# A change to a kernel

A Trainium2 kernel in Tile. Each change is traced through the code before it is run; then its result is given, and at the end why.

## The inputs

From the reference program:

~~~python
D_MODEL = 1024
BATCH = 1
SEQ = 256
DEPTH = 2
N_MIXERS = 2
N_POOL_GROUPS = 4
POOL_GROUP = D_MODEL // N_POOL_GROUPS
POOL_WINDOWS = (2, 4, 8, 16)
N_HEADS = 16
QK_NOPE = 64
QK_ROPE = 32
V_HEAD = 64
Q_LORA = D_MODEL // 4
KV_LORA = D_MODEL // 8
ROPE_THETA = 10000.0
D_FF = 11 * D_MODEL // 4
Q_BLOCK = 128
EPS = 1e-6
N_MOD = 9
N_POOL_LAYERS = (DEPTH + 1) // 2
N_MLA_LAYERS = DEPTH // 2
ATTN_SCALE = (QK_NOPE + QK_ROPE) ** -0.5
DEPTH_2 = 1
CONV_DIM = 512
CONV_WIDTH = 3
NSA_HEADS = 8
NSA_KV_GROUPS = 2
NSA_HPG = NSA_HEADS // NSA_KV_GROUPS
NSA_HEAD_DIM = 64
NSA_DIM = NSA_HEADS * NSA_HEAD_DIM
CMP_LEN = 32
CMP_STRIDE = 16
CMP_HIDDEN = 256
SLC_LEN = 64
SLC_TOPN = 8
SLC_FORCE_BONUS = 1e6
WINDOW = 512
NSA_QBLOCK = 64
GDN_HEADS = 4
GDN_HEAD_DIM = 128
GDN_DIM = GDN_HEADS * GDN_HEAD_DIM
GDN_CONV = 4
GDN_CHUNK = 64
N_BRANCH = 3
BRANCH_DIM = 512
D_IN = 3 * CONV_DIM + NSA_DIM + 6 * NSA_KV_GROUPS * NSA_HEAD_DIM + 3 * NSA_HEADS + 4 * GDN_DIM + 2 * GDN_HEADS
def setup_inputs(seed=0):
    out = dict(first_inputs(seed))
    for name, value in second_inputs(seed + 1).items():
        if name != "x":
            out[name + "_2"] = value
    return out
def setup_inputs(seed=0):
    import zlib
    import numpy as np
    out = dict(_drawn_inputs(seed))
    spreads = {}
    factors = {'pool_b': 3.349,
     'mla_q_norm': 4.126,
     'norm_mix_2': 5.455,
     'nsa_qk_gain_2': 57.127,
     'cmp_pe_2': 64.0,
     'gdn_a_log_2': 3.159,
     'gdn_out_gain_2': 64.0,
     'b_gate_2': 24.499,
     'norm_ffn_2': 19.041,
     'b_router_group_2': 26.766,
     'b_router_expert_2': 57.524,
     'cmp_w1_2': 3.42,
     'cmp_w2_2': 3.11}
    for name, (base, spread) in spreads.items():
        noise = np.random.default_rng([zlib.crc32(name.encode()), seed]).standard_normal(out[name].shape)
        drawn = base * np.exp(spread * noise) if base else spread * noise
        out[name] = __import__('jax').numpy.asarray(drawn.astype(out[name].dtype))
    for name, factor in factors.items():
        out[name] = (out[name] * factor).astype(out[name].dtype)
    return out
~~~

## The kernel

This version passes the check below. Parts that the changes do not touch are left out, as marked.

~~~python
import math
from contextlib import ExitStack, contextmanager
import numpy as np
import concourse.bass as bass
import concourse.tile as tile
from concourse import mybir
F32 = mybir.dt.float32
F32R = mybir.dt.float32r
I32 = mybir.dt.int32
AF = mybir.ActivationFunctionType
OP = mybir.AluOpType
AX = mybir.AxisListType
PSUM = bass.MemoryType.PSUM
S, D, FF = 256, 1024, 2816
KT = D // 128
EPS = 1e-6
class Core:
# ... lines 18 to 30 left out
    def pool(self, ctx, name, bufs=1, **kw):
        return ctx.enter_context(self.tc.tile_pool(name=name, bufs=bufs, reuse_waits="tile", **kw))
    def ring(self, ctx, tag, raw, split, side=None):
        pool = self.pool(ctx, "ring" + tag, side=side)
        for use, n in (("raw", raw), ("whi", split), ("wlo", split)):
            if n:
                self.rings[use].append((pool, n))
                self.turn[use] = 0
        ctx.callback(self.unring, pool)
    def unring(self, pool):
        for use in self.rings:
            self.rings[use] = [z for z in self.rings[use] if z[0] is not pool]
            self.turn[use] = 0
    def slot(self, use):
        which = sorted(((j + 0.5) / n + 1e-6 * i, i) for i, (_, n) in enumerate(self.rings[use]) for j in range(n))
        pool, n = self.rings[use][which[self.turn[use] % len(which)][1]]
        self.turn[use] += 1
        shape, dt = ([128, 2048], F32) if use == "raw" else ([128, 1024], F32R)
        return pool.tile(shape, dt, name=use, tag=use, bufs=n)
    def banks(self, ctx, tag, **n):
        self.nbank = n
        self.ps = ctx.enter_context(self.tc.tile_pool(name="ps" + tag, bufs=1, space=PSUM, reuse_waits="tile"))
    def bank(self, use):
        return self.ps.tile([128, 512], F32, name=use, tag=use, bufs=self.nbank[use])
    def acc(self):
        return self.bank("mm")
    def tp(self):
        return self.bank("tp")
    def small(self, n, name):
        return self.work.tile([128, n], F32, name=name, tag="small", bufs=24)
# ... lines 61 to 75 left out
        raw = self.slot("raw")
# ... lines 77 to 79 left out
    def weight(self, src, shape, raw=None):
        raw = self.load(src, shape) if raw is None else raw.rearrange("p (a b) -> p a b", a=shape[0])
# ... lines 82 to 92 left out
        mm = self.nc.tensor.matmul
        mm(out, xh, wh, start=start, stop=False)
        mm(out, xh, wl, start=False, stop=False)
        mm(out, xl, wh, start=False, stop=stop)
# ... lines 97 to 99 left out
    def vectors(self, name, parts):
# ... lines 101 to 104 left out
        at, sl = 0, []
# ... lines 106 to 110 left out
        t = self.tp()
# ... lines 112 to 115 left out
class Ada:
# ... lines 117 to 131 left out
        self.at = 0
# ... lines 133 to 146 left out
    def piece(self, l, s, v, j):
# ... lines 148 to 150 left out
        raw = k.ada.tile([128, 2, D], F32, name="araw", tag="araw", bufs=2)
        nc.sync.dma_start(raw, a["ada_w"][l].rearrange("(p j) n -> p j n", j=8)[:, 2 * j:2 * j + 2, vec * D:(vec + 1) * D])
        if j == 0:
            self.acc = k.ada.tile([128, D], F32, name="aacc", bufs=2)
        for i in range(2):
            c = self.c[:, 2 * j + i:2 * j + i + 1]
            if j == 0 and i == 0:
                nc.vector.tensor_scalar_mul(self.acc, raw[:, i, :], c)
            else:
                nc.vector.scalar_tensor_tensor(self.acc, raw[:, i, :], c, self.acc, op0=OP.mult, op1=OP.add)
        if j < 3:
            return
        if v < 2:
            p = k.tp()
            for m in range(KT):
                nc.tensor.matmul(p[:, m:m + 1], self.acc[:, m * 128:(m + 1) * 128], k.ones[:, 0:1], start=True, stop=True)
# ... lines 167 to 171 left out
        else:
            b = k.ada.tile([1, D], F32, name="brow", bufs=1)
            nc.sync.dma_start(b, a["ada_b"][l:l + 1, vec * D:(vec + 1) * D])
            nc.vector.tensor_add(self.acc[0:1, :], self.acc[0:1, :], b)
            r = k.ada.tile([128, D], F32, name="modg")
            nc.sync.dma_start(r, a["norm_g"][l, 2 * s + 1:2 * s + 2, :].partition_broadcast(128))
            for h in range(2):
                p = k.tp()
                nc.tensor.matmul(p, k.ones, self.acc[:, h * 512:(h + 1) * 512], start=True, stop=True)
# ... lines 181 to 183 left out
def norm_t(k, x):
    nc = k.nc
    y = k.work.tile([128, D], F32, name="y", bufs=2)
# ... lines 187 to 191 left out
def modulate(k, t, y, A, B, into=None):
# ... lines 193 to 198 left out
    for q in range(2):
        p = k.tp()
        h = k.work.tile([128, 4, 128], F32, name="hfull", tag="silu")
# ... lines 202 to 215 left out
def residual(k, x, halves, G, weight):
    nc = k.nc
    ss = k.small(2, "ss2")
    us = [k.work.tile([128, 512], F32, name="res_u", tag="silu") for h in range(2)]
# ... lines 220 to 229 left out
def ffn(k, ada, x, l, s, which):
    nc, a = k.nc, k.a
    w_in = a["ffn_w_in"][l, which].rearrange("(k p) f -> p k f", p=128)
# ... lines 233 to 248 left out
    def load(i):
        kind, c, g, k0, nk, w = pieces[i]
        if kind == "in":
            f0 = g * FF + c * 512
            loaded[i] = k.weight(w_in[:, k0:k0 + nk, f0:f0 + w], (nk, w))
        else:
            loaded[i] = k.weight(w_out[:, k0:k0 + 2, :], (2, D))
    def step(t, i):
# ... lines 257 to 259 left out
        if kind == "in":
# ... lines 261 to 263 left out
            if k0 == 0:
                st[g] = k.acc()
# ... lines 266 to 268 left out
            if k0 + nk == KT and g == 1:
                sl = k.work.tile([128, 512], F32, name="silu", bufs=2)
                nc.scalar.activation(sl[:, :w], st[0][:, :w], AF.Silu)
                nc.vector.tensor_mul(sl[:, :w], sl[:, :w], st[1][:, :w])
                p = k.tp()
# ... lines 274 to 278 left out
        else:
            if k0 == 0:
                st["o"] = [k.acc(), k.acc()]
# ... lines 282 to 302 left out
def pool(k, ada, x):
# ... lines 304 to 306 left out
    G = ada.need(0, 1, 2)
# ... lines 308 to 313 left out
    for m in range(KT):
        p = k.acc()
# ... lines 316 to 323 left out
    for t in range(2):
        halves = []
        for h in range(2):
            p = k.acc()
# ... lines 328 to 353 left out
def mla(k, ada, x):
    nc, a = k.nc, k.a
    A, B = ada.need(1, 1, 1), ada.need(1, 1, 0)
    G = ada.need(1, 1, 2)
# ... lines 358 to 363 left out
    w_in = a["mla_w_in"][0].rearrange("(k p) f -> p k f", p=128)
    ws = [k.weight(w_in[:, 4 * q:4 * q + 4, :], (4, 416)) for q in range(2)]
    cT = [k.mix.tile([128, 3, S], F32R, name=f"cT{z}") for z in "hl"]
    kr = k.mix.tile([128, S], F32, name="kr")
    for t in range(2):
        p = k.acc()
# ... lines 370 to 380 left out
        q = k.tp()
# ... lines 382 to 393 left out
    for t in range(2):
        for h in range(2):
            p = k.acc()
# ... lines 397 to 400 left out
    o = [k.work.tile([128, 16, 64], F32, name=f"o{t}", tag="y") for t in range(2)]
    den = [k.mix.tile([128, 16], F32, name=f"den{t}") for t in range(2)]
    wq, qT, kT = {}, {}, {}
    def keys(c):
# ... lines 405 to 409 left out
        for h in range(2):
            p = k.acc()
# ... lines 412 to 417 left out
    def queries(c, t):
        sl = slice(t * 128, (t + 1) * 128)
        p = k.acc()
# ... lines 421 to 429 left out
    def queries_t(c, t, qr):
        sl = slice(t * 128, (t + 1) * 128)
        pt = k.tp()
# ... lines 433 to 435 left out
    def scores(c, t, h):
        sl = slice(t * 128, (t + 1) * 128)
        p = k.bank("sc")
# ... lines 439 to 447 left out
    def turn(e):
        pt = k.tp()
# ... lines 450 to 454 left out
    def values(c, t, h, eT):
        po = k.bank("po")
        for i in range(2):
            hd = 4 * c + 2 * h + i
            for j in range(2):
                z = (2 * i + j) * 128
                nc.tensor.matmul(po[:, i * 64:(i + 1) * 64], eT[:, z:z + 128], v[:, j, hd * 64:hd * 64 + 64], start=j == 0, stop=j == 1)
        hd = 4 * c + 2 * h
        r = k.small(2, "rden")
        nc.vector.reciprocal(r, den[t][:, hd:hd + 2])
        nc.vector.tensor_mul(o[t][:, hd:hd + 2, :], po[:, :128].rearrange("p (i d) -> p i d", i=2),
                             r.rearrange("p (i o) -> p i o", o=1).to_broadcast([128, 2, 64]))
    keys(0)
    qr = [queries(0, t) for t in range(2)]
    for t in range(2):
        queries_t(0, t, qr[t])
    units = [(c, t, h) for c in range(4) for t in range(2) for h in range(2)]
    E_, T_ = {}, {}
    for n in range(len(units) + 2):
        if n < len(units):
            E_[n] = scores(*units[n])
            c, t, h = units[n]
            if c < 3:
                i = n % 4
                if i == 0:
                    keys(c + 1)
                elif i == 3:
                    queries_t(c + 1, 0, qr[0])
                    queries_t(c + 1, 1, qr[1])
                else:
                    qr[i - 1] = queries(c + 1, i - 1)
        if 1 <= n <= len(units):
            T_[n - 1] = turn(E_.pop(n - 1))
        if n >= 2:
            values(*units[n - 2], T_.pop(n - 2))
    w_o = a["mla_w_o"][0].rearrange("(k p) n -> p k n", p=128)
    oT = []
    for t in range(2):
        oh = k.mix.tile([128, KT, 128], F32R, name=f"oh{t}", tag=f"hh{t}")
        ol = k.mix.tile([128, KT, 128], F32R, name=f"ol{t}", tag=f"hl{t}")
        of = o[t].rearrange("p h d -> p (h d)")
        for q in range(2):
            p = k.tp()
            for i in range(4):
                nc.tensor.transpose(p[:, i * 128:(i + 1) * 128], of[:, (4 * q + i) * 128:(4 * q + i + 1) * 128], k.ident)
            k.split(oh[:, 4 * q:4 * q + 4, :], ol[:, 4 * q:4 * q + 4, :], p.rearrange("p (a b) -> p a b", a=4))
        oT.append((oh, ol))
    out = [[k.acc(), k.acc()] for t in range(2)]
    for m in range(KT):
        if m % 2 == 0:
            ws = k.weight(w_o[:, m:m + 2, :], (2, D))
        wh, wl = ws[m % 2]
        for t in range(2):
            for h in range(2):
                cl = slice(h * 512, (h + 1) * 512)
# ... lines 510 to 515 stand in the diff
def mid(v, n):
    return v.rearrange("p (o m) -> p o m", o=1).to_broadcast([v.shape[0], n, v.shape[1]])
class Hybrid:
    def __init__(self, k, x, moe):
        self.k, self.x, self.moe = k, x, moe
        nc, a = k.nc, k.a
        self.w_in = a["w_in_2"][0].rearrange("(k p) f -> p k f", p=128)
        vt, sl = k.vectors("v2", [
            a["norm_mix_2"].rearrange("o (m p) -> (o m) p", p=128),
            a["b_gate_2"].rearrange("o (m p) -> (o m) p", p=128),
            a["conv_a_w_2"].rearrange("o j (m p) -> (o j m) p", p=128),
            a["gdn_conv_w_2"].rearrange("o j (m p) -> (o j m) p", p=128),
        ])
        self.nmix, self.bg, self.cva, self.cvg = (vt[:, z] for z in sl)
        self.norm()
    def con(self, name, shape):
        t = self.p.tile(shape, F32, name=name)
        self.k.nc.scalar.dma_start(t, self.k.a[name])
        return t
    def row(self, name, src, n):
        t = self.p.tile([128, n], F32, name=name)
        self.k.nc.scalar.dma_start(t, src.partition_broadcast(128))
        return t
    def norm(self):
        k = self.k
# ... lines 541 to 550 stand in the diff
                k.mm3(p[:, j * S:(j + 1) * S], wh[:, j * 128:(j + 1) * 128], wl[:, j * 128:(j + 1) * 128],
                      self.h[0][:, m, :], self.h[1][:, m, :], m == 0, m == KT - 1)
        return p
    def tok(self, c0, n):
        k = self.k
        ps = [k.acc(), k.acc()]
        for q in range(2):
            ws = k.weight(self.w_in[:, 4 * q:4 * q + 4, c0:c0 + n], (4, n))
            for t in range(2):
                sl = slice(t * 128, (t + 1) * 128)
                for i in range(4):
                    m = 4 * q + i
                    k.mm3(ps[t][:, :n], self.h[0][:, m, sl], self.h[1][:, m, sl], *ws[i], m == 0, m == KT - 1)
        return ps
    def conv(self, out, src, w, j0, width, blocks):
        nc = self.k.nc
        nc.vector.tensor_scalar_mul(out, src, w[:, (width - 1) * blocks + j0:(width - 1) * blocks + j0 + 1])
        for d in range(1, width):
            c = (width - 1 - d) * blocks + j0
            nc.vector.scalar_tensor_tensor(out[:, d:], src[:, :S - d], w[:, c:c + 1], out[:, d:], op0=OP.mult, op1=OP.add)
    def l2(self, ss, n, eps_n, mul=1.0):
        return self.k.rms(ss, eps_n, mul, cols=n)
    def gdn_in(self):
        k = self.k
        nc, a = k.nc, k.a
        self.qkv = self.p.tile([128, 12, S], F32, name="qkv")
        for b in (4, 6, 8, 10, 0, 2):
            p = self.feat(self.w_in, 2840 + b * 128)
            for j in range(2):
                self.conv(self.qkv[:, b + j, :], p[:, j * S:(j + 1) * S], self.cvg, b + j, 4, 12)
            z = self.qkv[:, b:b + 2, :]
            nc.scalar.activation(z, z, AF.Silu)
        self.sz = [self.p.tile([128, 512], F32, name=f"sz{t}") for t in range(2)]
        self.beta = self.p.tile([128, 2, 4], F32, name="beta")
        self.g = self.p.tile([128, 2, 4], F32, name="g")
        u = self.p.tile([128, 2, 4], F32, name="ua")
        p0 = self.tok(4376, 260)
        for t in range(2):
            nc.scalar.activation(self.sz[t][:, :260], p0[t][:, :260], AF.Silu)
        p1 = self.tok(4636, 260)
        al = self.row("a_log", a["gdn_a_log_2"], 4)
        dt = self.row("dt_bias", a["gdn_dt_bias_2"], 4)
        for t in range(2):
            nc.scalar.activation(self.sz[t][:, 260:], p1[t][:, :252], AF.Silu)
            nc.vector.tensor_add(u[:, t, :], p1[t][:, 256:260], dt)
            nc.scalar.activation(self.beta[:, t, :], p1[t][:, 252:256], AF.Sigmoid)
        ea = self.p.tile([128, 4], F32, name="ea")
        nc.scalar.activation(ea, al, AF.Exp)
        m = self.p.tile([128, 2, 4], F32, name="um")
        nc.vector.scalar_tensor_tensor(m, u, -1.0, u, op0=OP.mult, op1=OP.max)
        e = self.p.tile([128, 2, 4], F32, name="ue")
        nc.scalar.activation(e, m, AF.Exp, scale=-1.0)
        d = self.p.tile([128, 2, 4], F32, name="ud")
        nc.vector.tensor_scalar_add(d, e, 2.0)
        nc.vector.reciprocal(d, d)
        nc.vector.tensor_mul(e, e, d)
# ... lines 607 to 623 left out
    def gp(self):
        return self.k.bank("gp").rearrange("p (h d) -> p h d", h=4)
# ... lines 626 to 628 left out
    def gdn_prep(self, t):
        k = self.k
        nc = k.nc
        mm, tr = nc.tensor.matmul, nc.tensor.transpose
# ... lines 633 to 635 left out
        p = self.gp()
# ... lines 637 to 642 left out
        p = self.gp()
# ... lines 644 to 650 left out
        pk = self.gp()
        self.four(lambda h: tr(pk[:, h, :], q[:, 4 + h, sl], k.ident))
        sq = k.work.tile([128, 4, 128], F32, name="gsq", tag="junk", bufs=1)
# ... lines 654 to 656 left out
        sq2 = k.work.tile([128, 4, 128], F32, name="gsq2", tag="y")
        nc.scalar.activation(sq2, q[:, 0:4, sl], AF.Square)
        p = self.gp()
# ... lines 660 to 672 left out
        p = self.gp()
# ... lines 674 to 676 left out
        p = self.gp()
# ... lines 678 to 680 left out
        p = self.gp()
# ... lines 682 to 687 left out
        p = self.gp()
# ... lines 689 to 691 left out
        p = self.gp()
        self.four(lambda h: mm(p[:, h, :], knT[:, h, :], q[:, h, sl], start=True, stop=True))
        at = self.g4("attnT", "attnT")
# ... lines 695 to 697 left out
        for i in range(1, 6):
            C = self.g4("C", "gc")
            nc.gpsimd.tensor_mul(C, MT, mid(self.lev[:, i, :], 4))
            p = self.gp()
# ... lines 702 to 704 left out
            p1 = self.gp()
            self.four(lambda h: mm(p1[:, h, :], W[:, h, :], X[:, h, :], start=True, stop=True))
            X2 = self.g4("X")
            if i < 5:
                p2 = self.gp()
# ... lines 710 to 716 left out
        pv = self.gp()
# ... lines 718 to 720 left out
        p = self.gp()
        self.four(lambda h: mm(p[:, h, :], X[:, h, :], vb[:, h, :], start=True, stop=True))
        u = self.g4("u", "u")
        nc.scalar.copy(u, p)
        p = self.gp()
        self.four(lambda h: mm(p[:, h, :], ke[:, h, :], X[:, h, :], start=True, stop=True))
        wT = self.g4("wT", "wT")
        nc.scalar.copy(wT, p)
        return dict(er=er, kd=kd, at=at, qd=qd, u=u, wT=wT, rq=rq)
    def gdn_scan(self, t, d):
        k = self.k
        nc = k.nc
        mm = nc.tensor.matmul
        o = self.g4("o")
        for j in range(2):
            r = slice(64 * j, 64 * j + 64)
            first, last = t == 0 and j == 0, t == 1 and j == 1
            st = self.state
            if first:
                vn = d["u"]
            else:
                p = self.gp()
                self.four(lambda h: mm(p[r, h, :], d["wT"][:, h, r], st[:, h, :], start=True, stop=True))
                vn = self.g4("vn")
                nc.vector.tensor_sub(vn[r], d["u"][r], p[r])
            if not last:
                ps = self.gp()
                self.four(lambda h: mm(ps[:, h, :], d["kd"][r, h, :], vn[r, h, :], start=True, stop=True))
                new = self.g4("state", "state")
                for h in range(4):
                    if first:
                        nc.vector.tensor_copy(new[:, h, :], ps[:, h, :])
                    else:
                        nc.vector.scalar_tensor_tensor(new[:, h, :], st[:, h, :], d["er"][:, h, 64 * j + 63:64 * j + 64], ps[:, h, :],
                                                       op0=OP.mult, op1=OP.add)
                self.state = new
            po = self.gp()
            for h in range(4):
                if not first:
                    mm(po[r, h, :], d["qd"][:, h, r], st[:, h, :], start=True, stop=False)
                mm(po[r, h, :], d["at"][r, h, r], vn[r, h, :], start=first, stop=True)
            nc.vector.tensor_mul(o[r], po[r], b3(d["rq"][r, :], 128))
        sq = k.work.tile([128, 4, 128], F32, name="gsq", tag="junk", bufs=1)
        ss = k.small(4, "sso")
        nc.scalar.activation(sq, o, AF.Square)
        nc.vector.tensor_reduce(ss, sq, axis=AX.X, op=OP.add)
        rn = k.rms(ss, 128.0, cols=4)
        nc.vector.tensor_mul(o, o, b3(rn, 128))
        nc.vector.tensor_mul(o, o, mid(self.gain, 4))
        nc.vector.tensor_mul(o, o, self.sz[t].rearrange("p (h e) -> p h e", h=4))
        self.to_feat(self.yT[2], t, o.rearrange("p h e -> p (h e)"))
    def to_feat(self, dst, t, y):
        k = self.k
        p = k.tp()
        for m in range(4):
            k.nc.tensor.transpose(p[:, m * 128:(m + 1) * 128], y[:, m * 128:(m + 1) * 128], k.ident)
        sl = slice(t * 128, (t + 1) * 128)
        k.split(dst[0][:, :, sl], dst[1][:, :, sl], p.rearrange("p (a b) -> p a b", a=4))
    def short_conv(self):
# ... lines 780 to 794 stand in the diff
        k = self.k
# ... lines 796 to 802 stand in the diff
        k = self.k
        nc, a = k.nc, k.a
        mm, tr = nc.tensor.matmul, nc.tensor.transpose
        rows = self.p.tile([128, 128], F32, name="gr")
        nc.gpsimd.memset(rows, 0.0)
        for i in range(2):
            nc.scalar.dma_start(rows[0:4, i * 64:(i + 1) * 64], a["nsa_qk_gain_2"][0])
        nc.scalar.dma_start(rows[32:64, :], a["cmp_pe_2"].rearrange("o k (j l) d -> (o k j) (l d)", l=2))
        p = k.tp()
        tr(p[:, 0:64], rows[0:64, :], k.ident[0:64, 0:64])
        self.qg = self.p.tile([128, 4], F32, name="qg")
        nc.vector.tensor_copy(self.qg, p[:, 0:4])
        pe = self.p.tile([128, 2, 16], F32, name="pe")
        nc.vector.tensor_copy(pe, p[:, 32:64].rearrange("p (k j) -> p k j", k=2))
        qs = self.p.tile([128, 1], F32, name="qs")
        nc.vector.tensor_scalar_mul(qs, self.qg[:, 0:1], 0.125)
        self.qT = self.p.tile([128, 4, S], F32, name="nqT")
        pq = self.tok(1536, 512)
        for t in range(2):
            v = pq[t].rearrange("p (h d) -> p h d", h=8)
            self.heads(v, 8, t, lambda z, t=t: self.q_out(z, t, qs))
        self.kT = self.p.tile([128, 4, S], F32, name="nkT")
        self.v = self.p.tile([128, 2, 2, 128], F32, name="nv")
        self.ng = self.p.tile([128, 2, 24], F32, name="ng")
        U2 = self.p.tile([128, 4, S], F32, name="U2")
        p1 = self.tok(2048, 512)
        for t in range(2):
            c = self.p.tile([128, 4, 2, 64], F32, name="ucm", tag="hw", bufs=2)
            src = p1[t][:, 0:256].rearrange("p (k d) -> p k d", k=4)
            for i in range(2):
                nc.scalar.copy(c[:, :, i, :], src)
            nc.scalar.copy(self.v[:, t, 0, :], p1[t][:, 384:512])
            p = k.tp()
            for m in range(4):
                tr(p[:, m * 128:(m + 1) * 128], c[:, m].rearrange("p i d -> p (i d)"), k.ident)
            pv = p.rearrange("p (m s) -> p m s", m=4)
            nc.vector.tensor_copy(U2[0:64, :, t * 128:(t + 1) * 128], pv[0:64])
            if t == 0:
                nc.vector.tensor_copy(U2[64:128, :, 0:127], pv[64:128, :, 1:128])
            else:
                nc.vector.tensor_copy(U2[64:128, :, 127:255], pv[64:128])
            self.heads(p1[t][:, 256:384].rearrange("p (h d) -> p h d", h=2), 2, t, lambda z, t=t: self.k_out(z, t, 0))
        p2 = self.tok(2560, 280)
        for t in range(2):
# ... lines 847 to 853 stand in the diff
        sq = self.p.tile([128, n, 64], F32, name="hsq", tag="hw", bufs=2)
        nc.scalar.activation(sq, v, AF.Square)
        ss = k.small(n, "hss")
        nc.vector.tensor_reduce(ss, sq, axis=AX.X, op=OP.add)
        rn = k.rms(ss, 64.0, cols=n)
        z = self.p.tile([128, n, 64], F32, name="hz", tag="hw2", bufs=2)
        nc.vector.tensor_mul(z, v, b3(rn, 64))
        out(z)
    def q_out(self, z, t, qs):
        k = self.k
        p = k.tp()
        zf = z.rearrange("p h d -> p (h d)")
        for m in range(4):
            k.nc.tensor.transpose(p[:, m * 128:(m + 1) * 128], zf[:, m * 128:(m + 1) * 128], k.ident)
        k.nc.scalar.mul(self.qT[:, :, t * 128:(t + 1) * 128], p.rearrange("p (m s) -> p m s", m=4), qs)
    def k_out(self, z, t, kind):
        k = self.k
        nc = k.nc
        d = self.p.tile([128, 2, 2, 64], F32, name="kdup", bufs=2)
        nc.gpsimd.tensor_copy(d[:, :, 0, :], z)
        nc.gpsimd.tensor_copy(d[:, :, 1, :], z)
        p = k.tp()
        for m in range(2):
            nc.tensor.transpose(p[:, m * 128:(m + 1) * 128], d[:, m].rearrange("p i d -> p (i d)"), k.ident)
        nc.vector.tensor_scalar_mul(self.kT[:, 2 * kind:2 * kind + 2, t * 128:(t + 1) * 128],
                                    p[:, :256].rearrange("p (m s) -> p m s", m=2), self.qg[:, 2 + kind:3 + kind])
    def compress(self, U2, pe):
        k = self.k
        nc, a = k.nc, k.a
        mm, tr = nc.tensor.matmul, nc.tensor.transpose
        w1 = a["cmp_w1_2"][0].rearrange("k (j p) f -> k p j f", p=128)
        w2 = self.p.tile([128, 2, 2, 64], F32, name="cw2")
        nc.scalar.dma_start(w2.rearrange("p k j d -> p (k j) d"), a["cmp_w2_2"][0].rearrange("k (j p) d -> p (k j) d", p=128))
        self.kcT = self.p.tile([128, 2, 32], F32, name="kcT")
        nc.gpsimd.memset(self.kcT, 0.0)
        self.vbd = self.p.tile([128, 8, 64], F32, name="vbd")
        rep = self.con("rep", [32, 128])
        bdm = self.con("bdm", [128, 8])
        for kd in range(2):
            R = self.p.tile([128, 16, 32], F32, name="R", bufs=2)
            nc.gpsimd.memset(R, 0.0)
            for g in range(2):
                base = U2[:, 2 * kd + g, :]
                src = bass.AP(base.tensor, base.offset, [list(base.ap[0]), [2, 16], [16, 15]])
                nc.gpsimd.tensor_copy(R[:, :, 16 * g:16 * g + 15], src)
            nc.gpsimd.tensor_copy(R[:, :, 31:32], pe[:, kd, :].rearrange("p (j o) -> p j o", o=1))
            ph = k.acc()
            for q in range(2):
                wv = k.load(w1[kd, :, 8 * q:8 * q + 8, :], (8, 256))
                if q == 0:
                    w0 = wv
            for fb in range(2):
                for j in range(16):
                    w = (w0 if j < 8 else wv)[:, j % 8, fb * 128:(fb + 1) * 128]
                    mm(ph[:, fb * 32:(fb + 1) * 32], w, R[:, j, :], start=j == 0, stop=j == 15)
# ... lines 909 to 913 left out
            po = k.tp()
# ... lines 915 to 917 left out
            if kd == 0:
# ... lines 919 to 926 left out
                p = k.tp()
# ... lines 928 to 931 left out
            else:
                nc.vector.tensor_copy(c[:, 0, :], po[0:32, 0:64])
                p = k.tp()
# ... lines 935 to 942 left out
    def nsa_attn(self, t):
        k = self.k
        nc = k.nc
        mm, tr = nc.tensor.matmul, nc.tensor.transpose
# ... lines 947 to 949 left out
        pc = k.acc()
        for b in range(4):
            mm(pc[:, b * 32:(b + 1) * 32], self.qT[:, b, sl], self.kcT[:, b // 2], start=True, stop=True)
        sc = self.p.tile([128, 8, 16], F32, name="sc", bufs=2)
        nc.vector.tensor_add(sc, pc[:, :128].rearrange("p (h n) -> p h n", h=8), self.amc[:, t])
# ... lines 955 to 957 left out
        nc.scalar.activation(sc, sc, AF.Exp)
        nc.vector.tensor_reduce(den[:, 0, :], sc, axis=AX.X, op=OP.add)
        p = k.tp()
        tr(p[:, :128], sc.rearrange("p h n -> p (h n)"), k.ident)
        pcT = self.p.tile([128, 128], F32, name="pcT")
        nc.scalar.copy(pcT, p[:, :128])
        po = [k.acc(), k.acc()]
        for h in range(8):
            r = slice((h % 2) * 64, (h % 2) * 64 + 64)
            g = h // 4
            p = k.bank("gp")
            pv = p.rearrange("p (k s) -> p k s", k=2)[:, :, :nk]
            for kd in range(2):
                mm(pv[:, kd, :], self.qT[r, h // 2, sl], self.kT[r, 2 * kd + g, :nk], start=True, stop=True)
            s = self.p.tile([128, 2, S], F32, name="ns", bufs=2)
            nc.vector.scalar_tensor_tensor(s[:, :, :nk], mid(self.dm[:, t, :nk], 2), SLOPES[h], pv, op0=OP.mult, op1=OP.add)
            mx = k.small(2, "nmx")
            nc.vector.tensor_reduce(mx, s[:, :, :nk], axis=AX.X, op=OP.max, negate=True)
            for kd in range(2):
                nc.scalar.activation(s[:, kd, :nk], s[:, kd, :nk], AF.Exp, bias=mx[:, kd:kd + 1], accum_out=den[:, 1 + kd, h:h + 1])
            pt = k.tp()
            for kd in range(2):
                for j in range(t + 1):
                    z = ((t + 1) * kd + j) * 128
                    tr(pt[:, z:z + 128], s[:, kd, j * 128:(j + 1) * 128], k.ident)
            sT = self.p.tile([128, 512], F32, name="nsT", bufs=2)
            nc.vector.tensor_copy(sT[:, :2 * nk], pt[:, :2 * nk])
            for kd in range(2):
                for j in range(t + 1):
                    z = ((t + 1) * kd + j) * 128
                    mm(po[kd][:, h * 64:(h + 1) * 64], sT[:, z:z + 128], self.v[:, j, kd, g * 64:(g + 1) * 64], start=j == 0, stop=j == t)
        rd = self.p.tile([128, 3, 8], F32, name="nrd", bufs=2)
        nc.vector.reciprocal(rd, den)
        nc.vector.tensor_mul(rd, rd, self.ng[:, t, :].rearrange("p (b h) -> p b h", b=3))
        nc.vector.tensor_scalar_mul(rd[:, 0, :], rd[:, 0, :], self.vc[:, t:t + 1])
        y = k.work.tile([128, 8, 64], F32, name="yn", tag="y")
        w = self.p.tile([128, 8, 64], F32, name="ynw", bufs=2)
        hd = lambda z: z.rearrange("p (h d) -> p h d", h=8)
        nc.vector.tensor_mul(y, hd(po[0]), b3(rd[:, 1, :], 64))
        nc.vector.tensor_mul(w, hd(po[1]), b3(rd[:, 2, :], 64))
        nc.gpsimd.tensor_add(y, y, w)
        pcv = k.acc()
        mm(pcv, pcT, self.vbd.rearrange("p h d -> p (h d)"), start=True, stop=True)
        w = self.p.tile([128, 8, 64], F32, name="ynw2", tag="ynw", bufs=2)
        nc.vector.tensor_mul(w, hd(pcv), b3(rd[:, 0, :], 64))
        nc.vector.tensor_add(y, y, w)
        self.to_feat(self.yT[1], t, y.rearrange("p h d -> p (h d)"))
    def branch(self, r):
        k = self.k
        nc, a = k.nc, k.a
        w = a["w_branch_2"][0].rearrange("r (k p) d -> r p k d", p=128)
        m = self.gt[:, 0:KT, :]
        if r == 1:
            self.mh = [k.mix.tile([128, KT, S], F32R, name=f"M{z}", tag=f"H{z}") for z in "hl"]
            mh = self.mh
# ... lines 1013 to 1019 stand in the diff
                        k.mm3(p[:, j * S:(j + 1) * S], ws[i][0][:, cl], ws[i][1][:, cl], self.yT[r][0][:, i, :], self.yT[r][1][:, i, :],
                              i == 0, i == 3)
                d = 4 * c + 2 * b
                pv = p.rearrange("p (j s) -> p j s", j=2)
                gt = self.gt[:, r * 8 + d:r * 8 + d + 2, :]
                nc.vector.tensor_mul(gt, pv, gt)
                if r:
                    nc.gpsimd.tensor_add(m[:, d:d + 2, :], m[:, d:d + 2, :], gt)
                if r == 1:
                    k.split(mh[0][:, d:d + 2, :], mh[1][:, d:d + 2, :], m[:, d:d + 2, :])
    def merge(self):
        k = self.k
# ... lines 1032 to 1038 stand in the diff
                sl = slice(t * 128, (t + 1) * 128)
                for h in range(2):
                    cl = slice(h * 512, (h + 1) * 512)
                    for j in range(2):
                        i = 2 * q + j
                        k.mm3(out[t][h], mh[0][:, i, sl], mh[1][:, i, sl], ws[j][0][:, cl], ws[j][1][:, cl], i == 0, i == KT - 1)
                    if q == 3:
                        with k.tc.high_priority(2000):
                            nc.vector.tensor_add(self.x[t][:, cl], self.x[t][:, cl], out[t][h])
    def run(self):
        k = self.k
        tc = k.tc
        self.yT = [[k.mix.tile([128, 4, S], F32R, name=f"yT{r}{z}") for z in "hl"] for r in range(3)]
        self.gt = k.mix.tile([128, 24, S], F32, name="gt")
# ... lines 1053 to 1072 stand in the diff
class Moe:
    def __init__(self, k, ctx, x):
        self.k, self.ctx, self.x = k, ctx, x
        a = k.a
        self.wg = a["w_expert_gate_2"][0].rearrange("e (p k) f -> e p k f", p=128)
        self.wu = a["w_expert_up_2"][0].rearrange("e (p k) f -> e p k f", p=128)
        self.wd = a["w_expert_down_2"][0].rearrange("e (p k) d -> e p k d", p=128)
    def con(self, name, shape):
        t = self.early.tile(shape, F32, name=name)
        self.k.nc.scalar.dma_start(t, self.k.a[name])
        return t
    def prefetch(self):
        k = self.k
        nc, a = k.nc, k.a
        self.early = k.pool(self.ctx, "early", side="right")
        self.ahead = [self.early.tile([128, 2048], F32, name="raw", tag="raw", bufs=4) for i in range(4)]
        for i, raw in enumerate(self.ahead):
            w = (self.wg, self.wu)[i // 2]
            nc.sync.dma_start(raw.rearrange("p (a b) -> p a b", a=4), w[0][:, 4 * (i % 2):4 * (i % 2) + 4, :])
        self.mc = self.con("moe_rows", [128, 36 + 2 * CAP])
        self.lt = self.con("ltri", [128, 128])
        self.fold = self.con("fold", [128, 64])
        self.wr = self.early.tile([128, KT, 36], F32, name="wr")
        nc.scalar.dma_start(self.wr[:, :, 0:4], a["w_router_group_2"][0].rearrange("(p k) g -> p k g", p=128))
        nc.scalar.dma_start(self.wr[:, :, 4:36], a["w_router_expert_2"][0].rearrange("(p k) g -> p k g", p=128))
        self.br = self.early.tile([128, 36], F32, name="br")
        nc.scalar.dma_start(self.br[:, 0:4], a["b_router_group_2"].partition_broadcast(128))
        nc.scalar.dma_start(self.br[:, 4:36], a["b_router_expert_2"].partition_broadcast(128))
        gain = self.early.tile([128, KT], F32, name="gcol")
        nc.scalar.dma_start(gain, a["norm_ffn_2"].rearrange("o (p k) -> (o p) k", p=128))
        nc.vector.tensor_mul(self.wr, self.wr, b3(gain, 36))
    def norm(self):
        k = self.k
        nc = k.nc
        self.h = []
        gain = self.p.tile([128, D], F32, name="fgain", tag="yh", bufs=3)
        nc.scalar.dma_start(gain, k.a["norm_ffn_2"].partition_broadcast(128))
        self.L = self.p.tile([128, 2, 36], F32, name="L")
        ys, xT, ss, rs = [], [], [], []
        for t in range(2):
            xk = self.x[t].rearrange("p (f k) -> p k f", k=KT)
            xT.append(self.p.tile([128, KT, 128], F32, name="mxT", tag="xg", bufs=2))
            for q in range(2):
                z = k.acc()
                for i in range(4):
                    nc.tensor.transpose(z[:, i * 128:(i + 1) * 128], xk[:, 4 * q + i, :], k.ident)
                (nc.scalar.copy, nc.vector.tensor_copy)[q](xT[t][:, 4 * q:4 * q + 4, :], z.rearrange("p (a b) -> p a b", a=4))
        for t in range(2):
            ss.append(k.small(1, "ss"))
            sq = self.p.tile([128, D], F32, name="msq", tag="yh", bufs=3)
            nc.scalar.activation(sq, self.x[t], AF.Square, accum_out=ss[t])
            rs.append(k.rms(ss[t], D))
        for t in range(2):
            ys.append(self.p.tile([128, D], F32, name="my", tag="yl", bufs=3))
            nc.gpsimd.tensor_mul(ys[t], self.x[t], gain)
            p = k.tp()
# ... lines 1129 to 1139 left out
    def route(self):
# ... lines 1141 to 1197 left out
        p = k.acc()
        mm = nc.tensor.matmul
# ... lines 1200 to 1211 left out
    def dispatch(self, R, n):
        k = self.k
        nc = k.nc
        mm = nc.tensor.matmul
        xg = self.p.tile([128, n, KT, 128], F32R, name="xg", bufs=2)
        S_ = []
# ... lines 1218 to 1221 left out
        for m in range(KT):
            p = k.acc()
# ... lines 1224 to 1234 left out
    def gates(self, S_, G, n):
        k = self.k
        gs = self.p.tile([128, n], F32, name="gs", bufs=2)
        p = k.tp()
        for i in range(n):
            for t in range(2):
                k.nc.tensor.matmul(p[:, i:i + 1], S_[t][:, i, :].bitcast(F32), G[:, t, i:i + 1], start=t == 0, stop=t == 1)
        k.nc.vector.tensor_copy(gs, p[:, :n])
        return gs
    def back(self, S_, i):
        k = self.k
        p = k.tp()
# ... lines 1247 to 1255 left out
    def up(self, src, x):
        k = self.k
        nc = k.nc
        mm = nc.tensor.matmul
        pa = [k.acc(), k.acc()]
# ... lines 1261 to 1271 left out
    def glu(self, sg, su):
        k = self.k
        nc = k.nc
        mm = nc.tensor.matmul
        pt = k.tp()
# ... lines 1277 to 1288 left out
    def down(self, wd, hT, gs):
        k = self.k
        nc = k.nc
        mm = nc.tensor.matmul
        py = [k.acc(), k.acc()]
# ... lines 1294 to 1315 left out
    def combine(self, ys, C_):
        k = self.k
        nc = k.nc
        for t in range(2):
            for h in range(2):
                cl = slice(h * 512, (h + 1) * 512)
                p = k.acc()
# ... lines 1323 to 1326 left out
    def rest(self):
        k = self.k
        nc, tc = k.nc, k.tc
        for c in range(1, S // CAP):
            R = self.keep.tile([128, 2, 32], F32, name="Rc")
            G = self.keep.tile([128, 2, 32], F32, name="Gc")
            nc.vector.tensor_scalar_sub(R, self.R, float(c * CAP))
            nc.vector.tensor_copy(G, self.G)
            with tc.For_i(0, 32, 1) as e:
                xg, S_ = self.dispatch(R[:, :, 0:1], 1)
                gs, c = self.gates(S_, G[:, :, 0:1], 1), self.back(S_, 0)
# ... lines 1338 to 1343 left out
    def all(self):
# ... lines 1345 to 1349 left out
        def slots(b):
            if b < 16:
                g[b] = self.gates(D_[b][1], self.G[:, :, 2 * b:2 * b + 2], 2)
# ... lines 1353 to 1356 left out
              with k.tc.issue_after(self.end.ins) if e == 0 else ExitStack(), k.tc.issue_after(self.exp.ins) if e == 0 else ExitStack():
                U[e] = self.up((self.wg[e], self.wu[e]), D_[e // 2][0][:, e % 2])
            if e == 0:
                slots(0)
            if 1 <= e <= 32:
                i = e - 1
                Y[i] = self.down(self.wd[i], T.pop(i), g[i // 2][:, i % 2:i % 2 + 1])
            if e < 32:
                T[e] = self.glu(*U.pop(e))
            if e % 2 == 0:
                disp(e // 2 + 1)
                slots(e // 2 + 1)
            if e >= 3 and e % 2:
                b = (e - 3) // 2
                self.combine([Y.pop(2 * b), Y.pop(2 * b + 1)], C_.pop(b))
    def run(self, ctx):
        k = self.k
        tc = k.tc
        k.rings["raw"].append((self.early, 4))
        k.ring(ctx, "3", 0, 2)
        self.keep = k.pool(ctx, "keep")
        with ExitStack() as c:
            self.p = k.pool(c, "moe")
            self.split, pre = [], []
            for i in range(NPRE):
                z = self.piece(None)
                pre.append(z)
            self.split = pre
            with tc.high_priority(2000):
                self.norm()
                self.route()
            self.all()
        most = k.nc.values_load(self.cmax[0:1, 0:1], min_val=0, max_val=S)
        with tc.If(most > CAP):
            with tc.tile_pool(name="rest", bufs=1) as self.p:
                self.rest()
UPTO = 99
START = 0
def body(ctx, tc, a):
    k = Core(ctx, tc, a)
    nc = k.nc
    x = [k.const.tile([128, D], F32, name=f"x{t}") for t in range(2)]
    def load_x(t):
        nc.sync.dma_start(x[t], a["x"][0, t * 128:(t + 1) * 128, :])
    if START > 5:
        load_x(0)
        load_x(1)
    done = lambda: [nc.sync.dma_start(a["out"][0, t * 128:(t + 1) * 128, :], x[t]) for t in range(2)]
    k.ring(ctx, "", 2, 6)
    with ExitStack() as c1:
        k.ring(c1, "1", 1, 2)
        k.work = k.pool(c1, "work1", bufs=2)
        if START < 6:
            first(c1, k, x, load_x)
    if UPTO <= 5:
# ... lines 1412 to 1418 stand in the diff
            Hybrid(k, x, moe).run()
        else:
            moe.prefetch()
    if UPTO <= 6:
        return done()
    with ExitStack() as c3:
        k.banks(c3, "3", mm=6, tp=2)
        k.work = k.pool(c3, "work3", bufs=2)
        moe.run(c3)
    done()
def first(ctx, k, x, load_x):
    tc, a = k.tc, k.a
    k.ada = ctx.enter_context(tc.tile_pool(name="ada", bufs=2))
    @contextmanager
    def phase(name, **n):
        with ExitStack() as c:
            k.banks(c, name, **(n or dict(mm=6, tp=2)))
            k.mix = c.enter_context(tc.tile_pool(name=name, bufs=1, reuse_waits="tile"))
            yield
    with phase("ffn_a"):
        k.norm_g, _ = k.vectors("norm_g", [a["norm_g"].rearrange("l v (m p) -> (l v m) p", p=128)])
        ada = Ada(k)
        ada.step(2)
        load_x(0)
        ada.step(2)
        load_x(1)
        ada.step(4)
        ffn(k, ada, x, 0, 0, 0)
    if UPTO <= 0:
        return
    with phase("pool"):
        pool(k, ada, x)
    if UPTO <= 1:
        return
    with phase("ffn_b"):
        ffn(k, ada, x, 0, 2, 1)
        ffn(k, ada, x, 1, 0, 0)
    if UPTO <= 3:
        return
    with phase("mla", mm=2, sc=2, po=2, tp=2):
        mla(k, ada, x)
    if UPTO <= 4:
        return
    with phase("ffn_c"):
        ffn(k, ada, x, 1, 2, 1)
_INS = ["x", "c", "ada_w", "ada_b", "norm_g", "ffn_w_in", "ffn_w_out", "pool_w", "pool_b", "pool_scale",
        "mla_w_in", "mla_q_norm", "mla_kv_norm", "mla_w_uq", "mla_w_uk", "mla_w_uv", "mla_w_o",
        "norm_mix_2", "w_in_2", "conv_a_w_2", "nsa_qk_gain_2", "cmp_pe_2", "cmp_w1_2", "cmp_w2_2", "gdn_conv_w_2", "gdn_a_log_2",
        "gdn_dt_bias_2", "gdn_out_gain_2", "w_branch_2", "w_gate_2", "b_gate_2", "w_out_2",
        "norm_ffn_2", "w_router_group_2", "b_router_group_2", "w_router_expert_2", "b_router_expert_2",
        "w_expert_gate_2", "w_expert_up_2", "w_expert_down_2"]
def constants():
    c = {"ident": np.eye(128, dtype=np.float32)}
    band = np.zeros((S, 4, S), np.float32)
    t = np.arange(S)
# ... lines 1474 to 1483 left out
    same = i // 64 == j // 64
# ... lines 1485 to 1526 left out
~~~

## The check

Each version is built for the chip and then run in the instruction-level simulator with its race detector on. The run must end, and the outputs must be finite and agree with the reference within bounds. A version can fail by a data race, a semaphore race, a deadlock, NaN or inf, wrong values, a read of memory that it has not written, or a refusal by the build. The simulator fills memory that was never written with NaN and refuses most reads of bytes that still belong to an earlier tile. Tile gives a tile its slot at its first write; tiles of one tag take their slots in the order in which the code first writes them, while other ready work may be reordered; a deadlock over slots is found when the kernel is built.

## Change 1, to the kernel above

~~~diff
--- before.py
+++ after.py
@@ -510,6 +510,7 @@
                 k.mm3(out[t][h], oT[t][0][:, m, :], oT[t][1][:, m, :], wh[:, cl], wl[:, cl], m == 0, m == KT - 1)
     for t in range(2):
         residual(k, x[t], out[t], G, 1.0)
+LOW = 3000
 SLOPES = [2.0 ** -(h + 1) for h in range(8)]
 def b3(v, n):
     return v.rearrange("p (m o) -> p m o", o=1).to_broadcast([v.shape[0], v.shape[1], n])
@@ -541,10 +542,10 @@
         self.h = [k.mix.tile([128, KT, S], F32R, name=f"H{z}") for z in "hl"]
         for t in range(2):
             modulate(k, t, norm_t(k, self.x[t]), self.nmix, None, self.h)
-    def feat(self, w, c0, acc=None):
+    def feat(self, w, c0, use="mm"):
         k = self.k
         ws = k.weight(w[:, :, c0:c0 + 256], (KT, 256))
-        p = acc or k.acc()
+        p = k.bank(use)
         for j in range(2):
             for m in range(KT):
                 wh, wl = ws[m]
@@ -780,15 +781,15 @@
         k = self.k
         nc = k.nc
         for b in (0, 2):
-            cc = k.work.tile([128, 2, S], F32, name="cc", tag="y")
-            pc = self.feat(self.w_in, 512 + b * 128)
+            cc = k.work.tile([128, 2, S], F32, name="cc", tag="silu")
+            pc = self.feat(self.w_in, 512 + b * 128, "fl")
             nc.scalar.copy(cc, pc.rearrange("p (j s) -> p j s", j=2))
-            px = self.feat(self.w_in, 1024 + b * 128)
+            px = self.feat(self.w_in, 1024 + b * 128, "fl")
             nc.vector.tensor_mul(cc, cc, px.rearrange("p (j s) -> p j s", j=2))
-            y = k.work.tile([128, 2, S], F32, name="yc", tag="y")
+            y = k.work.tile([128, 2, S], F32, name="yc", tag="silu")
             for j in range(2):
                 self.conv(y[:, j, :], cc[:, j, :], self.cva, b + j, 3, 4)
-            pb = self.feat(self.w_in, b * 128)
+            pb = self.feat(self.w_in, b * 128, "fl")
             nc.vector.tensor_mul(y, y, pb.rearrange("p (j s) -> p j s", j=2))
             k.split(self.yT[0][0][:, b:b + 2, :], self.yT[0][1][:, b:b + 2, :], y)
     def gates(self, r):
@@ -796,7 +797,7 @@
         nc, a = k.nc, k.a
         w = a["w_gate_2"][0].rearrange("(k p) f -> p k f", p=128)
         for c in range(4 * r, 4 * r + 4):
-            p = self.feat(w, c * 256)
+            p = self.feat(w, c * 256, "fl")
             for j in range(2):
                 nc.scalar.activation(self.gt[:, 2 * c + j, :], p[:, j * S:(j + 1) * S], AF.Sigmoid, bias=self.bg[:, 2 * c + j:2 * c + j + 1])
     def nsa_in(self):
@@ -847,7 +848,7 @@
             self.heads(p2[t][:, 0:128].rearrange("p (h d) -> p h d", h=2), 2, t, lambda z, t=t: self.k_out(z, t, 1))
             nc.scalar.copy(self.v[:, t, 1, :], p2[t][:, 128:256])
             nc.scalar.activation(self.ng[:, t, :], p2[t][:, 256:280], AF.Sigmoid)
-        self.compress(U2, pe)
+        return U2, pe
     def heads(self, v, n, t, out):
         k = self.k
         nc = k.nc
@@ -1013,7 +1014,7 @@
         for c in range(2):
             ws = k.weight(w[r, :, :, c * 512:(c + 1) * 512], (4, 512))
             for b in range(2):
-                p = k.acc()
+                p = k.bank("fl")
                 for j in range(2):
                     cl = slice((2 * b + j) * 128, (2 * b + j + 1) * 128)
                     for i in range(4):
@@ -1032,7 +1033,7 @@
         nc, a = k.nc, k.a
         mh = self.mh
         w_out = a["w_out_2"][0].rearrange("(k p) n -> p k n", p=128)
-        out = [[k.acc(), k.acc()] for t in range(2)]
+        out = [[k.bank(use) for h in range(2)] for use in ("mm", "fl")]
         for q in range(4):
             ws = k.weight(w_out[:, 2 * q:2 * q + 2, :], (2, D))
             for t in range(2):
@@ -1053,20 +1054,25 @@
         with tc.tile_pool(name="gdn", bufs=1, reuse_waits="tile", side="right") as self.p:
             self.gdn_consts()
             self.gdn_in()
+            with tc.high_priority(-LOW):
+                self.short_conv()
+                self.gates(0)
             for t in range(2):
                 self.gdn_scan(t, self.gdn_prep(t))
-            self.short_conv()
-            self.gates(0)
-            self.gates(1)
         with tc.tile_pool(name="nsa", bufs=1, reuse_waits="tile", side="right") as self.p:
             self.nsa_consts()
-            self.nsa_in()
+            U2, pe = self.nsa_in()
+            with tc.high_priority(-LOW):
+                self.gates(1)
+            self.compress(U2, pe)
+            with tc.high_priority(-LOW):
+                self.gates(2)
+                self.branch(0)
+                self.branch(2)
             for t in range(2):
                 self.nsa_attn(t)
         self.moe.prefetch()
-        self.gates(2)
-        for r in (0, 2, 1):
-            self.branch(r)
+        self.branch(1)
         self.merge()
 CAP = 64
 NPRE = 2
@@ -1412,7 +1418,7 @@
         return done()
     moe = Moe(k, ctx, x)
     with ExitStack() as c2:
-        k.banks(c2, "2", mm=4, tp=2, gp=2)
+        k.banks(c2, "2", mm=2, fl=2, tp=2, gp=2)
         k.work = k.pool(c2, "work2", bufs=2)
         k.mix = k.pool(c2, "hybrid")
         if START < 7:
~~~

### Trace

1. Hunks in order.
   - `LOW = 3000` is a module constant.
   - `feat` takes a tag name and calls `k.bank(use)`.
   - `short_conv` moves `cc` and `yc` from work tag "y" to "silu", and its three `feat` calls to PSUM tag "fl". `gates` also moves to "fl".
   - `nsa_in` returns `U2, pe` and no longer calls `compress`.
   - `branch` takes "fl" banks.
   - `merge` takes two "mm" and two "fl" banks.
   - `run` moves `short_conv` and `gates(0)` before the scans, `gates(1)` before `compress`, and `gates(2)`, `branch(0)`, `branch(2)` before `nsa_attn`. All of these sit under `high_priority(-LOW)`. `branch(1)` stays after the prefetch.
   - `banks` goes from mm=4, tp=2, gp=2 to mm=2, fl=2, tp=2, gp=2.

2. PSUM size. Each bank tile is `[128, 512]` F32, 2 KiB per partition. 2+2+2+2 = 8 banks, and the PSUM page gives 8 per partition. It fits exactly, as 4+2+2 did.

3. Is any "mm" user left that keeps more than two banks alive?
   - `gdn_in`: each `feat` takes one. Bank n is read by `conv` for both j, and two calls later its slot comes round with those reads earlier in the code.
   - `tok(4376, 260)` takes both. Both are read by the Silu loop before `tok(4636, 260)` takes them again, and the latter's reads are finished in the next loop.
   - `nsa_in`: `pq` takes both. `heads` reads `v` for the square and for `tensor_mul(z, v, ...)`, t=0 and t=1, before `p1 = self.tok(2048, 512)`. `p1` is read by the copies and `heads` before `p2`, and `p2` is consumed in its own loop.
   - `compress`: one `ph` per kd. The readers of `ph` are left out, but they belong to that trip.
   - `nsa_attn(0)`: `pc` takes slot 0, `po[0]` slot 1, and `po[1]` slot 0 once `tensor_add(sc, pc...)` has read `pc`. Are there other readers of `pc` after `po` is written? Lines 955 to 957 are left out; they come before `po` is created, so even a reader there is earlier than the first write of `po[1]`.
   - `pcv` needs the slot of `po[0]`, whose last reader `tensor_mul(y, hd(po[0]), ...)` stands before it. `nsa_attn(1)` needs the slot of `po[1]`, read by `tensor_mul(w, hd(po[1]), ...)`, also before. Two slots suffice.

4. "fl" users. In `short_conv`, `pc` is copied out before `px`, `px` is multiplied in before `pb`, and `pb` needs only the slot of `pc`. In `gates`, each bank is read by two Sigmoids in its own trip, and in `branch` by one `tensor_mul`. One bank is live at a time, two with overlap.

5. `merge` holds four banks: `out[0]` is two "mm" and `out[1]` two "fl", indexed `out[t][h]` as before. The earlier owners are `pcv`/`po[1]` in "mm" and the last two banks of `branch(1)` in "fl". All have their readers earlier in the code. Each bank holds a single accumulation group with start at i == 0, so no group clears another's bits.

6. Tag "silu" in `work2`, bufs=2. `modulate` already uses it from `Hybrid.__init__` with `[128, 4, 128]`, 2 KiB. `cc` and `yc` are `[128, 2, 256]`, also 2 KiB, so nothing grows. First trip b=0: `cc` in slot 0, `yc` in slot 1. Trip b=2: the new `cc` needs the old `cc`, whose last reader is the first trip's `conv`; the new `yc` needs the old `yc`, last read by `k.split`. All are earlier in the code. Why the move matters: "y" is also used by `gsq2` and `yn`, and a low-priority owner of "y" would delay the scan. Either tag would be correct.

7. Can the new priorities make a slot cycle? First writes within a tag follow code order. For every tag above, the tile that must leave has all its accesses earlier in the code than the tile that comes. The earliest unfinished instruction in code order can therefore always proceed, however low its priority. The rings need a separate look.

8. Rings in this phase. Ring "1" is closed with c1, so raw has 2 slots and the split tags 6 each. `feat` loads 2048 elements into one raw slot and, at 1024 per split tile, two slots of each kind; `weight` and its splitting are partly left out. The code order is `gdn_in`, `short_conv`, `gates(0)`, `nsa_in`, `gates(1)`, `compress`, `gates(2)`, `branch(0)`, `branch(2)`, `branch(1)`, `merge`. `compress` holds both raw slots (`w0`, `wv`) until the `ph` matmuls. Those need `R`, from `U2` and `pe`, both written in `nsa_in`. Nothing between needs a third raw slot, because `gates(1)` stands before and `gates(2)` after. The scans print no weight load. `nsa_in` weights may have to wait behind low-priority `short_conv` weights, which costs time only.

9. Data of the moved calls.
   - `short_conv` reads `self.h`, `self.cva` and writes `yT[0]`. `gates` reads `self.h`, `self.bg` and writes `gt`. `run` makes `yT` and `gt` before `gdn_in`.
   - `branch(0)` reads `yT[0]` and gt blocks 0..7, written by `gates(0)` with c 0..3.
   - `branch(2)` reads `yT[2]`, written by both scans through `to_feat`, and gt 16..23 from `gates(2)` with c 8..11, which stands right before it.
   - `branch(1)` reads `yT[1]`, written by `nsa_attn`, and gt 8..15 from `gates(1)`. The sum order is still 0, 2, 1.

10. Tile `mh` shares tags Hh and Hl, bufs 1, with `self.h`. Its first write is the `k.split` in `branch(1)`. The last readers of `self.h` are in `gates(2)`, earlier in the code, so the write waits for them. Is `mh` made when r is 2? No, `if r == 1` guards it, and the split has the same guard.

11. Pool lifetimes. The gdn and nsa pools lie on the right side. The moved calls make tiles only in work, ring and PSUM pools, none in `self.p`, so the reuse of gdn's bytes by nsa is unaffected. `U2` and `pe` are read by `compress` while the nsa pool is still open, under the same `self.p`. The `early` pool still opens after it closes.

12. Names and signature. The printed `feat` callers pass either two arguments or "fl", and no printed one passes `acc=`. The first phases have no "fl" key but never call `feat`. `LOW` is defined before `run` executes. Is a negative argument legal for `high_priority`? The passing code only uses 2000. The Trainium skill does not say, and this stays the one open builder question.

13. Weighing. Engines and operands are unchanged: ScalarE and VectorE read the "fl" banks, GpSimd touches none. Arithmetic order is the same. The riskiest new access is `po[1]` taking the slot of `pc` with only two "mm" banks. It is closed by `nc.vector.tensor_add(sc, pc[:, :128]...)` standing before `po`'s first matmul. The forecast is a pass, with small doubt over the negative priority and unprinted lines.

Verdict before the run: it passes the check (chance of passing: 90 in 100).

### Result

The version passed the check.

## Why change 1 passed

A near version deadlocked:

~~~text
DeadlockException: Deadlock detected!
Tile raw_11807 (needed by I-11808, InstDMACopy from kernel.py::78) is waiting for a slot of tag 'raw' (without tag= or offset=, a tile's tag is its name) of pool 'early' (bufs=4); all of that tag's slots are held by raw_11111, raw_11112, raw_11113, raw_11114.
Tile mm_11274 (needed by I-11298, InstMatmult from kernel.py::94) is waiting for a slot of tag 'mm' (without tag= or offset=, a tile's tag is its name) of pool 'ps2' (bufs=2); all of that tag's slots are held by mm_11272, mm_11273.
[cut]
~~~

From that version to this one:

~~~diff
--- before.py
+++ after.py
@@ -1034,5 +1034,5 @@
         mh = self.mh
         w_out = a["w_out_2"][0].rearrange("(k p) n -> p k n", p=128)
-        out = [[k.acc(), k.acc()] for t in range(2)]
+        out = [[k.bank(use) for h in range(2)] for use in ("mm", "fl")]
         for q in range(4):
             ws = k.weight(w_out[:, 2 * q:2 * q + 2, :], (2, D))
~~~

The easiest place to break is `merge`. Its four output banks stay live together: each is filled across all four q trips, and the `tensor_add` that reads it comes only at `q == 3`. With `mm=2, fl=2` no single tag can hold four.

The line that keeps it right is `out = [[k.bank(use) for h in range(2)] for use in ("mm", "fl")]`. It takes two banks from each tag, and the earlier owners of both tags have their readers earlier in the code.

The near version differs only there, with `[[k.acc(), k.acc()] for t in range(2)]`, which is four "mm" tiles. The message reports `mm_11274` waiting while `mm_11272` and `mm_11273` hold both slots. In trip q = 0 the third tile's first matmul needs a slot, but the first two release theirs only after q = 3, and q = 3 cannot get its weights: each q takes two `whi` and two `wlo` slots of the ring's 6 each, so q = 3 needs those of q = 0, which the waiting t = 1 matmuls of q = 0 have still to read. The `raw_11807` wait in pool 'early' is likely a consequence further down.

The rule is that a tag has `bufs` slots and a tile holds one until its last access. It comes from Tile's behaviour and the message. The old kernel's four-tile line was protected by `mm=4`. In the other printed code that runs under `k.banks(c2, "2", ...)`, at most two "mm" tiles are live: `po[1]` follows `pc`'s reader, and `pcv` follows `po[0]`'s reader.

On a chip. No chip run of this version is shown, and a pass in the simulator leaves that open.

The trace in hindsight. The forecast was right. Step 5 decided it, with two "mm" and two "fl" banks in `merge`; steps 3 and 4 show that two slots of each tag suffice elsewhere. One clause of step 9 is false: `gates(2)` does not stand right before `branch(2)`, because `branch(0)` stands between them; `gates(2)` is still earlier in the code, so the conclusion holds. Step 13 named the reuse of `pc`'s slot by `po[1]` as the riskiest access; the near run shows that the bank count in `merge` was the tighter place, and step 5 had closed it. The result settles the doubt in step 12: the builder accepts `high_priority(-LOW)`. It also settles for this build the ring order in step 8, which rested partly on left-out lines of `weight`, and the left-out readers of `ph` and `pc` in step 3.

To carry over. When a change splits a PSUM tag's slots between two tags, count for every user how many banks are live at once, above all output accumulators held across a whole reduction loop, against the new `bufs` of the tag each one names.
